# A change to a kernel

A Trainium2 kernel in raw Bass. Each change is traced through the code before it is run; then its result is given, and at the end why.

## The inputs

From the reference program:

~~~python
D_MODEL = 1024
BATCH = 1
SEQ = 2048
DEPTH = 1
N_MIXERS = 2
ATTN_HEADS = 16
ATTN_KV_HEADS = 2
ATTN_HEAD_DIM = 64
WINDOW = 128
BLOCK = 128
ATTN_QKV_WIDTH = (ATTN_HEADS + 2 * ATTN_KV_HEADS) * ATTN_HEAD_DIM
MLSTM_HEADS = 8
MLSTM_QK_DIM = 64
MLSTM_V_DIM = 128
CHUNK = 64
MLSTM_IN_WIDTH = MLSTM_HEADS * (2 * MLSTM_QK_DIM + 2 * MLSTM_V_DIM) + 2 * MLSTM_HEADS
D_FF = 2816
CONV_WIDTH = 3
PLE_DIM = 256
LN_EPS = 1e-5
ALPHA = (2.0 * DEPTH) ** 0.25
BETA = (8.0 * DEPTH) ** -0.25
kernel_name = "hybrid_swa_sink_mlstm_convffn_deepnorm"
N_ATTN_LAYERS = _n_layers_of(0)
N_MLSTM_LAYERS = _n_layers_of(1)
_drawn_inputs = setup_inputs
def setup_inputs(seed: int = 0) -> dict:
    key = jax.random.key(seed)
    ks = jax.random.split(key, 24)
    nrm = lambda k, shape: jax.random.normal(k, shape, jnp.float32)
    NA, NM = N_ATTN_LAYERS, N_MLSTM_LAYERS
    f_bias = jnp.broadcast_to(jnp.linspace(3.0, 6.0, MLSTM_HEADS, dtype=jnp.float32), (NM, MLSTM_HEADS))
    mlstm_b_gates = jnp.concatenate(
        [0.1 * nrm(ks[8], (NM, MLSTM_HEADS)), f_bias + 0.1 * nrm(ks[9], (NM, MLSTM_HEADS))], axis=-1)
    return {
        "x": nrm(ks[0], (BATCH, SEQ, D_MODEL)),
        "p": nrm(ks[1], (DEPTH, BATCH, SEQ, PLE_DIM)),
        "attn_w_qkv": nrm(ks[2], (NA, D_MODEL, ATTN_QKV_WIDTH)) * D_MODEL ** -0.5,
        "attn_b_qkv": 0.02 * nrm(ks[3], (NA, ATTN_QKV_WIDTH)),
        "attn_sinks": 0.5 * nrm(ks[4], (NA, ATTN_HEADS)),
        "attn_w_o": nrm(ks[5], (NA, ATTN_HEADS * ATTN_HEAD_DIM, D_MODEL)) * (ATTN_HEADS * ATTN_HEAD_DIM) ** -0.5 * BETA,
        "mlstm_w_in": nrm(ks[6], (NM, D_MODEL, MLSTM_IN_WIDTH)) * D_MODEL ** -0.5,
        "mlstm_b_gates": mlstm_b_gates,
        "mlstm_w_out": nrm(ks[7], (NM, MLSTM_HEADS * MLSTM_V_DIM, D_MODEL)) * (MLSTM_HEADS * MLSTM_V_DIM) ** -0.5 * BETA,
        "ln1_g": 1.0 + 0.02 * nrm(ks[10], (DEPTH, D_MODEL)),
        "ln1_b": 0.02 * nrm(ks[11], (DEPTH, D_MODEL)),
        "ffn_w_up": nrm(ks[12], (DEPTH, D_MODEL, 2 * D_FF)) * D_MODEL ** -0.5,
        "ffn_conv_w": nrm(ks[13], (DEPTH, CONV_WIDTH, 2 * D_FF)) * CONV_WIDTH ** -0.5,
        "ffn_conv_b": 0.02 * nrm(ks[14], (DEPTH, 2 * D_FF)),
        "ffn_w_down": nrm(ks[15], (DEPTH, D_FF, D_MODEL)) * D_FF ** -0.5 * BETA,
        "ple_w": nrm(ks[16], (DEPTH, PLE_DIM, D_MODEL)) * PLE_DIM ** -0.5,
        "ple_gate_w": nrm(ks[17], (DEPTH, D_MODEL, D_MODEL)) * D_MODEL ** -0.5,
        "ple_gate_b": 0.02 * nrm(ks[18], (DEPTH, D_MODEL)),
        "ln2_g": 1.0 + 0.02 * nrm(ks[19], (DEPTH, D_MODEL)),
        "ln2_b": 0.02 * nrm(ks[20], (DEPTH, D_MODEL)),
    }
def setup_inputs(seed=0):
    import zlib
    import numpy as np
    out = dict(_drawn_inputs(seed))
    spreads = {}
    factors = {'attn_b_qkv': 5.879,
     'attn_sinks': 5.822,
     'ln1_g': 2.987,
     'ln1_b': 2.894,
     'ffn_conv_b': 6.984,
     'ple_gate_b': 64.0,
     'ln2_g': 8.07,
     'ln2_b': 8.379}
    for name, (base, spread) in spreads.items():
        noise = np.random.default_rng([zlib.crc32(name.encode()), seed]).standard_normal(out[name].shape)
        drawn = base * np.exp(spread * noise) if base else spread * noise
        out[name] = __import__('jax').numpy.asarray(drawn.astype(out[name].dtype))
    for name, factor in factors.items():
        out[name] = (out[name] * factor).astype(out[name].dtype)
    return out
~~~

## The kernel

This version passes the check below. Parts that the changes do not touch are left out, as marked.

~~~python
from contextlib import ExitStack
import concourse.bass as bass
from concourse import mybir
F32 = mybir.dt.float32
F32R = mybir.dt.float32r
ALU = mybir.AluOpType
ACT = mybir.ActivationFunctionType
P = 128
SEQ, D = 2048, 1024
HEADS, KV, HD = 16, 2, 64
FF, PLE = 2816, 256
T = 1024
NCH = SEQ // T
TT = T // P
KT = D // P
HALF = 512
PAIRS = HEADS // KV
NF = FF // P
GROUPS = NF // 2
ALPHA = 2.0 ** 0.25
EPS = 1e-5
MASKED = -1e30
U_K, U_V, U_Q, U_O, U_P, U_G, U_F = 0, 1, 2, 10, 18, 20, 28
UNITS = U_F + 3 * NF
RAW_COUNT = (1 + 10 + (UNITS - 12) // 2, 1 + (UNITS - 12) // 2)
def build(nc, x, p, w_qkv, b_qkv, sinks, w_o, ln1_g, ln1_b, w_up, conv_w, conv_b, w_down,
          ple_w, gate_w, gate_b, ln2_g, ln2_b, out):
    x_v = x.rearrange("b (c t p) d -> (b c) p t d", t=TT, p=P)
    p_v = p.rearrange("l b (c t p) d -> (l b c) p t d", t=TT, p=P)
    out_v = out.rearrange("b (c t p) d -> (b c) t p d", t=TT, p=P)
    wqkv_v = w_qkv.rearrange("l (k p) n -> (l p) k n", p=P)
    wo_v = w_o.rearrange("l (two k p) n -> l two p k n", two=KV, p=HD)
    wup_v = w_up.rearrange("l (k p) n -> (l p) k n", p=P)
    wdn_v = w_down.rearrange("l (f p) n -> (l p) f n", p=P)
    wg_v = gate_w.rearrange("l (k p) n -> (l p) k n", p=P)
    wp_v = ple_w.rearrange("l (k p) n -> (l p) k n", p=P)
    with ExitStack() as ctx:
        base = 16512
        ctx.enter_context(nc.sbuf_tensor("arena", [P, (nc.sbuf_usable_end - base) // 4 - 16], F32))
        taken = [base]
        def at(name, shape, dt, offset):
            return nc.alloc_sbuf_tensor_at(name, shape, dt, offset=offset)
        def room(nbytes):
            o = taken[0]
            taken[0] += (nbytes + 31) // 32 * 32
            assert taken[0] <= nc.sbuf_usable_end
            return o
        def small(name, shape, dt=F32):
            n = 4
            for s in shape[1:]:
                n *= s
            return at(name, shape, dt, room(n))
        r1 = room(8 * KT * T)
        xT = [at(f"xT{i}", [P, KT, T], F32R, r1 + 4 * KT * T * i) for i in range(2)]
        r2 = room(8 * KT * T)
        oT = [at(f"oT{i}", [P, PAIRS, T], F32R, r2 + 4 * PAIRS * T * i) for i in range(2)]
# ... lines 57 to 65 left out
        g2_b = at("g2_b", [P, D], F32, r2 + 16384)
        b2_b = at("b2_b", [P, D], F32, r2 + 20480)
        gate_bb = at("gate_bb", [P, D], F32, r2 + 24576)
        half_tmp = at("half_tmp", [P, 2, HALF], F32, r2 + 28672)
# ... lines 70 to 114 left out
        mv = small("mv", [P, TT, 2])
        rstd = small("rstd", [P, TT, 1])
        mhalf = small("mhalf", [P, 1])
        ysum = small("ysum", [P, TT, 1])
        nmean = small("nmean", [P, TT, 1])
        ysq = small("ysq", [P, TT, 1])
        ps = [ctx.enter_context(nc.psum_tensor(f"ps{i}", [P, HALF], F32)) for i in range(8)]
        def sem(name):
            return ctx.enter_context(nc.semaphore(name))
        raw_in = [sem("raw_in0"), sem("raw_in1")]
        w_hi, w_lo, rows_done = sem("w_hi"), sem("w_lo"), sem("rows_done")
        waited = sem("waited")
        const_in, const_ok, turned, cols_ok = sem("const_in"), sem("const_ok"), sem("turned"), sem("cols_ok")
        x_in_ok = [sem("x_in_ok0"), sem("x_in_ok1"), sem("x_in_ok2")]
        x_turned, x_hi, x_lo = sem("x_turned"), sem("x_hi"), sem("x_lo")
        k_ps, k_sum, k_hi, k_lo = sem("k_ps"), sem("k_sum"), sem("k_hi"), sem("k_lo")
        v_ps, v_sum, v_turned, v_ok, masks_ok = sem("v_ps"), sem("v_sum"), sem("v_turned"), sem("v_ok"), sem("masks_ok")
        q_ps, q_sum, q_hi, q_lo = sem("q_ps"), sem("q_sum"), sem("q_hi"), sem("q_lo")
        qk_done, logits_ok, sink_arg, exp_done = sem("qk_done"), sem("logits_ok"), sem("sink_arg"), sem("exp_done")
        rden_ok, prob_ok, prob_turned = sem("rden_ok"), sem("prob_ok"), sem("prob_turned")
        probT_ok = [sem("probT_ok0"), sem("probT_ok1")]
        pv_done, o_hi, o_lo, kv_kept = sem("pv_done"), sem("o_hi"), sem("o_lo"), sem("kv_kept")
        y_in, wo_ps, wo_acc, z_ok = sem("y_in"), sem("wo_ps"), sem("wo_acc"), sem("z_ok")
        gate_in, prod_half, act_hi_half, act_half = (sem("gate_in"), sem("prod_half"), sem("act_hi_half"),
                                                     sem("act_half"))
        p_in_ok, p_turned, p_hi, p_lo = sem("p_in_ok"), sem("p_turned"), sem("p_hi"), sem("p_lo")
        ple_ps, ple_ok, ln1_in, ln2_in = sem("ple_ps"), sem("ple_ok"), sem("ln1_in"), sem("ln2_in")
        z_turned, x1_sum, x1_hi, x1_lo, x1_rows = (sem("z_turned"), sem("x1_sum"), sem("x1_hi"),
                                                   sem("x1_lo"), sem("x1_rows"))
        gate_ps, gate_sum, gate_sig, gate_acc = sem("gate_ps"), sem("gate_sum"), sem("gate_sig"), sem("gate_acc")
        ln1_var, ln1_rstd = sem("ln1_var"), sem("ln1_rstd")
        up_ps, h_ok, conv_g, conv_done, gelu_ok = (sem("up_ps"), sem("h_ok"), sem("conv_g"),
                                                   sem("conv_done"), sem("gelu_ok"))
        prod_ok, act_hi, act_lo = sem("prod_ok"), sem("act_hi"), sem("act_lo")
        down_ps, down_acc = sem("down_ps"), sem("down_acc")
        y_done, y_summed, ln2_mean, ln2_sq = sem("y_done"), sem("y_summed"), sem("ln2_mean"), sem("ln2_sq")
        ln2_scaled, ln2_rstd, ln2_ok, ln2_ok_last, stored = (sem("ln2_scaled"), sem("ln2_rstd"), sem("ln2_ok"),
                                                           sem("ln2_ok_last"), sem("stored"))
        CREDIT = {"w_lo": 1, "up_ps": 3, "q_sum": 2, "q_lo": 2, "qk_done": 5, "logits_ok": 1,
                  "pv_done": 2, "o_lo": 2, "act_lo": 1, "h_ok": 4, "conv_done": 1, "down_ps": 1,
                  "down_acc": 4, "stored": 1}
        CR = CREDIT
        def raw_of(u):
            return 0 if u == 0 or 2 <= u <= 11 else (1 if u == 1 else (u + 1) % 2)
        def raw_turn(u):
            if u < 2:
                return 0
            if u <= 11:
                return u - 1
            return 11 + (u - 13) // 2 if raw_of(u) == 0 else 1 + (u - 12) // 2
        def slot_of(u):
            if u < U_O:
                return u % 2
            if u < U_P:
                return (u - U_O) % 4
            if u < U_F:
                return (u - U_P) % 4
            return (0, 1, 0, 1)[u - U_F] if u < U_F + 4 else (0, 1, 2, 3, 0, 1)[(u - U_F - 4) % 6] if u < UNITS - 2 \
                else 2 + u % 2
        def split(slot):
            return wst[slot]
        def as_k(w):
            return w[:, :].rearrange("p (k m) -> p k m", k=KT)
        def as_2(w):
            return w[:, :].rearrange("p (k n) -> p k n", k=2)
        def wait_apart(eng, s, value):
            eng.wait_ge(s, value)
            eng.sem_inc(waited, 1)
        def f32(ap):
            return ap.bitcast(F32)
        block = ctx.enter_context(nc.Block())
        @block.sync
        def _(sp):
            def stationary(u, wv, col, w_lo_least):
                r = raw_of(u)
                wait_apart(sp, w_lo, w_lo_least)
                d = as_k(raw[r])
                sp.dma_start(d[:, 0:4, :], wv[:, 0:4, bass.ds(col, P)]).then_inc(raw_in[r], 16)
                sp.dma_start(d[:, 4:8, :], wv[:, 4:8, bass.ds(col, P)]).then_inc(raw_in[r], 16)
            def queries(j, w_lo_least):
                wait_apart(sp, w_lo, w_lo_least)
                d = as_k(raw[0])
                for h in range(2):
                    sp.dma_start(d[:, :, h * HD:(h + 1) * HD],
                                 wqkv_v[:, :, bass.ds((j + h * PAIRS) * HD, HD)]).then_inc(raw_in[0], 16)
            def moving_rows(u, wv, k, h, w_lo_least):
                r = raw_of(u)
                wait_apart(sp, w_lo, w_lo_least)
                for i in range(2):
                    sp.dma_start(raw[r][:, i * HALF:(i + 1) * HALF],
                                 wv[:, k + i, h * HALF:(h + 1) * HALF]).then_inc(raw_in[r], 16)
            def out_rows(i, w_lo_least):
                r = raw_of(U_O + i)
                h, k = i // 4, 2 * (i % 4)
                wait_apart(sp, w_lo, w_lo_least)
                for a in range(2):
                    sp.dma_start(as_2(raw[r])[a * HD:(a + 1) * HD, :, :],
                                 wo_v[0, a, :, k:k + 2, h * HALF:(h + 1) * HALF]).then_inc(raw_in[r], 16)
            def down_rows(u, f, w_lo_least):
                r = raw_of(u)
                wait_apart(sp, w_lo, w_lo_least)
                for i in range(2):
                    sp.dma_start(raw[r][:, i * HALF:(i + 1) * HALF],
                                 wdn_v[:, f, i * HALF:(i + 1) * HALF]).then_inc(raw_in[r], 16)
            with sp.Fori(0, NCH) as c:
# ... lines 220 to 257 left out
                sp.dma_start(g2_b[:, :], ln2_g[0, :].partition_broadcast(P)).then_inc(ln2_in, 16)
                sp.dma_start(b2_b[:, :], ln2_b[0, :].partition_broadcast(P)).then_inc(ln2_in, 16)
                with sp.Fori(1, GROUPS) as g:
                    n = n0 + U_F + 4 + (g - 1) * 6
# ... lines 262 to 271 left out
        def _(pe):
            pe.sem_inc(up_ps, CR["up_ps"])
            pe.sem_inc(qk_done, CR["qk_done"])
            pe.sem_inc(pv_done, CR["pv_done"])
            pe.sem_inc(down_ps, CR["down_ps"])
            def mm3(o, a, b, start, stop):
                pe.matmul(o, a[0], b[0], start=start, stop=False, skip_group_check=True)
                pe.matmul(o, a[0], b[1], start=False, stop=False, skip_group_check=True)
                return pe.matmul(o, a[1], b[0], start=False, stop=stop, skip_group_check=True)
            pe.wait_ge(const_ok, 3)
            pe.wait_ge(const_in, 16 * 8)
            for i, n in enumerate((88, 88, 26)):
                pe.transpose(ps[i][:, 0:n], rows[0:n, i, :], ident[0:n, 0:n]).then_inc(turned, 1)
            def x_turn(c, n):
                h, k = n // 8, n % 8
                if n in (0, 4, 8):
                    pe.wait_ge(x_in_ok[n // 4], (c + 1) * 16)
                if n >= 6:
                    pe.wait_ge(x_lo, c * 16 + n - 5)
                for i in range(4):
                    last = pe.transpose(ps[(4, 5, 6, 7, 0, 1)[n % 6]][:, i * P:(i + 1) * P],
                                        x_in[:, 4 * h + i, k * P:(k + 1) * P], ident[:, :])
                last.then_inc(x_turned, 1)
# ... lines 295 to 307 left out
            def project_v(c):
                w = split(slot_of(U_V))
                pe.wait_ge(w_lo, c * UNITS + U_V + 1 + CR["w_lo"])
                for h in range(2):
                    for k in range(KT):
                        last = mm3(ps[4 + h][:, :], [as_k(w[i])[:, k, :] for i in range(2)],
                                   [xT[i][:, k, h * HALF:(h + 1) * HALF] for i in range(2)], k == 0, k == KT - 1)
                    last.then_inc(v_ps, 1)
            def v_turn(c):
                for h in range(2):
                    pe.wait_ge(v_sum, c * 2 + h + 1)
                    for i in range(4):
                        last = pe.transpose(ps[6 + h][:, i * P:(i + 1) * P],
                                            v_tmp[:, (4 * h + i) * P:(4 * h + i + 1) * P], ident[:, :])
                    last.then_inc(v_turned, 1)
            def pair(c, j, par, q, qk, pv, other=None):
                J = c * PAIRS + j
                w = split((par + 1) % 2)
                for b in range(TT):
# ... lines 327 to 360 left out
                    if pv:
# ... lines 362 to 369 left out
                        last.then_inc(pv_done, 1)
            def rows_part(c, u, lhs, kk, k, tiles, first, last_k, done, before=None):
                w = split(slot_of(u))
                for t in tiles:
                    if before:
                        before(t)
                    last = mm3(ps[t][:, :], [lhs[i][:, k, t * P:(t + 1) * P] for i in range(2)],
                               [as_2(w[i])[:, kk, :] for i in range(2)], first, last_k)
                    if last_k:
                        last.then_inc(done, 1)
                return last
            def rows_unit(c, u, lhs, k0, a, first, last_k, done, before=None, between=None):
                pe.wait_ge(w_lo, c * UNITS + u + 1 + CR["w_lo"])
                for kk in range(2):
                    if between:
                        between(k0 + kk)
                    last = rows_part(c, u, lhs, kk, k0 + kk, range(4 * a, 4 * a + 4), first and kk == 0,
                                     last_k and kk == 1, done, before if kk == 0 else None)
                if a == 1 and not last_k:
                    last.then_inc(rows_done, 1)
            def up(c, f, F):
                for a in range(2):
                    w = split(a)
                    pe.wait_ge(w_lo, f["w"] + a)
                    for h in range(2):
                        pe.wait_ge(h_ok, F * 4 + a * 2 + h - 3 + CR["h_ok"])
                        for k in range(KT):
                            last = mm3(ps[2 * a + h][:, :], [as_k(w[i])[:, k, :] for i in range(2)],
                                       [xT[i][:, k, h * HALF:(h + 1) * HALF] for i in range(2)],
                                       k == 0, k == KT - 1)
                        last.then_inc(up_ps, 1)
            def down(c, g, wl, last_group=False):
# ... lines 402 to 405 left out
                G = (c * GROUPS + g) * 16
# ... lines 407 to 416 left out
            with pe.Fori(0, NCH) as c:
# ... lines 418 to 437 left out
                def first_units(b):
                    k = b // 2
                    rows_part(c, U_O + k // 2, oT, k % 2, k, (2 * (b % 2), 2 * (b % 2) + 1), k == 0, False, wo_ps)
                pair(c, 8, 0, False, False, True, first_units)
                for i in range(2):
                    rows_unit(c, U_O + i, oT, 2 * i, 1, i == 0, False, wo_ps,
                              lambda t: pe.wait_ge(o_lo, (c + 1) * 2 * PAIRS + CR["o_lo"] - (t < 7)) if i == 0 else None)
                pe.wait_ge(o_lo, (c + 1) * 2 * PAIRS + CR["o_lo"])
                for a in range(2):
                    for i in range(2, 4):
                        rows_unit(c, U_O + i, oT, 2 * i, a, False, i == 3, wo_ps)
                for a in range(2):
                    for i in range(4):
                        rows_unit(c, U_O + 4 + i, oT, 2 * i, a, i == 0, i == 3, wo_ps,
                                  (lambda t: pe.wait_ge(wo_acc, c * 16 + t + 1)) if i == 0 else None)
                    if a == 0:
                        pe.wait_ge(p_in_ok, (c + 1) * 16)
# ... lines 455 to 464 left out
                        def before(t):
                            if h == 0 and t >= 4:
                                pe.wait_ge(wo_acc, c * 16 + 8 + t + 1)
                            if h == 1:
                                pe.wait_ge(ple_ok, c * 16 + t + 1)
                        rows_unit(c, U_P + h, pT, 0, a, True, True, ple_ps, before)
                def x1_turn(n):
                    h, k = n // 8, n % 8
                    if n < 4:
                        pe.wait_ge(ple_ok, c * 16 + 12 + n + 1)
                    else:
                        pe.wait_ge(x1_sum, c * 16 + n - 3)
                    if k == 0:
                        pe.wait_ge(z_ok, c * 8 + 4 * h + 4)
                    for i in range(4):
                        last = pe.transpose(ps[4 + n % 4][:, i * P:(i + 1) * P],
                                            y[:, 4 * h + i, k * P:(k + 1) * P], ident[:, :])
                    last.then_inc(z_turned, 1)
                for n in range(4):
                    x1_turn(n)
                def turn_between(k):
                    if k > 0:
                        for n in ([3 + k] if k <= 4 else [2 * k - 2, 2 * k - 1]):
                            x1_turn(n)
                    pe.wait_ge(x1_lo, c * 16 + k + 1)
# ... lines 490 to 512 left out
                def group(g):
                    w = c * UNITS + (g - 1) * 6 + U_F + 4 + 1 + CR["w_lo"]
                    up(c, {"w": w}, c * NF + g * 2)
                    down(c, g - 1, w + 3)
                    up(c, {"w": w + 4}, c * NF + g * 2 + 1)
# ... lines 518 to 521 left out
        def _(sc):
# ... lines 523 to 534 left out
            sc.sem_inc(stored, CR["stored"])
            def high(c, u, turn, freed):
                r = raw_of(u)
                sc.wait_ge(raw_in[r], (turn + 1) * 32)
                if freed is not None:
                    sc.wait_ge(*freed)
                sc.activation(split(slot_of(u))[0][:, :], raw[r][:, :], ACT.Copy).then_inc(w_hi, 1)
            def high_of(c, u, freed):
                high(c, u, c * RAW_COUNT[raw_of(u)] + raw_turn(u), freed)
            def up_used(F, a):
                return up_ps, F * 4 + a * 2 + 2 + CR["up_ps"]
            def down_used(G):
                return down_ps, (G + 1) * 16 + CR["down_ps"]
            def rows_used(c, u):
                if U_P <= u < U_G:
                    return ple_ps, c * 16 + (u - U_P + 1) * 8
                i, s, a = (u - U_O, wo_ps, 0) if u < U_P else (u - U_G, gate_ps, 6)
                return (s, c * 16 + (i // 4 + 1) * 8) if i % 4 == 3 else (rows_done, c * 12 + a + i - i // 4 + 1)
            def copy(o, i):
                return sc.activation(o, i, ACT.Copy)
            def pair(c, j, par, q, qk, pv):
                J = c * PAIRS + j
# ... lines 557 to 577 left out
            def q_high(J, half):
                m = J * 2 + half
                sc.wait_ge(q_sum, m + 1 + CR["q_sum"])
                sc.wait_ge(qk_done, (J - 1) * 8 + half * 4 + 4 + CR["qk_done"])
                copy(qT[0][:, half * HALF:(half + 1) * HALF], q_tmp[:, half * HALF:(half + 1) * HALF]).then_inc(q_hi, 1)
            def out_high(J, j, g):
                sc.wait_ge(pv_done, J * 8 + 4 * g + 4 + CR["pv_done"])
                copy(oT[0][:, j, g * HALF:(g + 1) * HALF], ps[6 + g][:, :]).then_inc(o_hi, 1)
            def exps(J, b):
                sc.wait_ge(logits_ok, J * 8 + b + 1 + CR["logits_ok"])
                for h in range(2):
                    sc.activation(logit[:, b, h, :], logit[:, b, h, :], ACT.Exp, bias=negm[:, b, h:h + 1],
                                  scale=-1.0, accum_out=den[:, b, h:h + 1])
                if b % 2 == 1:
                    sc.wait_ge(sink_arg, J * 4 + b // 2 + 1)
                    sc.activation(esink[:, b - 1:b + 1, :], smx[:, b - 1:b + 1, :], ACT.Exp).then_inc(exp_done, 1)
            with sc.Fori(0, NCH) as c:
# ... lines 595 to 616 left out
                sc.wait_ge(kv_kept, c + 1)
                high_of(c, U_O + 2, None)
                high_of(c, U_O + 3, None)
                for i in range(4, 8):
                    high_of(c, U_O + i, rows_used(c, U_O + i - 4))
# ... lines 622 to 636 left out
                def sigmoids(h, a):
                    for t in range(4 * a, 4 * a + 4):
                        sc.wait_ge(gate_sum, c * 16 + h * 8 + t + 1)
                        sc.activation(gate[:, t, :], gate[:, t, :], ACT.Sigmoid).then_inc(gate_sig, 1)
# ... lines 641 to 649 left out
                def copy_h(F, a):
                    for h in range(2):
                        sc.wait_ge(up_ps, F * 4 + a * 2 + h + 1 + CR["up_ps"])
                        if a == 0 and h == 0:
                            sc.wait_ge(conv_done, F + CR["conv_done"])
                        copy(hb[:, a, 2 + h * HALF:2 + (h + 1) * HALF], ps[2 * a + h][:, :]).then_inc(h_ok, 1)
                def do_gelu(F):
                    sc.wait_ge(conv_g, F + 1)
                    sc.activation(gelu[:, :], conv[:, 0, :], ACT.Gelu_apprx_tanh).then_inc(gelu_ok, 1)
                def do_act(F, s, G):
                    sc.wait_ge(prod_ok, F + 1)
                    sc.wait_ge(down_ps, G * 16 + CR["down_ps"])
                    copy(act[0][:, s, :], prod[:, :]).then_inc(act_hi, 1)
                def ffn_high(g, i):
                    u = U_F + 4 + i
                    if i in (2, 3):
                        freed = down_used(c * GROUPS + g - 2)
                    else:
                        freed = up_used(c * NF + 2 * g - (1 if i < 2 else 0), i % 2)
                    high(c, u, c * RAW_COUNT[raw_of(u)] + raw_turn(u) + (g - 1) * 3, freed)
                F = c * NF
# ... lines 671 to 680 left out
                ffn_high(1, 1)
                do_gelu(F + 1)
                do_act(F + 1, 1, c * GROUPS)
                def group(g, last):
                    F = c * NF + g * 2
                    ffn_high(g, 2)
                    ffn_high(g, 3)
                    copy_h(F, 0)
                    ffn_high(g, 4)
                    copy_h(F, 1)
                    ffn_high(g, 5)
                    do_gelu(F)
                    do_act(F, 0, c * GROUPS + g)
                    if last:
                        high_of(c, UNITS - 2, None)
                        high_of(c, UNITS - 1, None)
                    copy_h(F + 1, 0)
                    if not last:
                        ffn_high(g + 1, 0)
                        copy_h(F + 1, 1)
                        ffn_high(g + 1, 1)
                        do_gelu(F + 1)
                        do_act(F + 1, 1, c * GROUPS + g)
                    else:
                        do_gelu(F + 1)
                        copy_h(F + 1, 1)
                        for s, ok, done in ((slice(0, HALF), prod_half, act_hi_half), (slice(HALF, T), prod_ok, act_hi)):
                            sc.wait_ge(ok, c + 1 if ok is prod_half else F + 2)
                            copy(act[0][:, 1, s], prod[:, s]).then_inc(done, 1)
                with sc.Fori(1, GROUPS - 1) as g:
                    group(g, False)
                group(GROUPS - 1, True)
                def store(t):
                    if t < TT - 1:
                        sc.wait_ge(ln2_ok, c * (TT - 1) + t + 1)
                    else:
                        sc.wait_ge(ln2_ok_last, c + 1)
                    sc.dma_start(out_v[c, t, :, :], y[:, t, :]).then_inc(stored, 16)
                def squares(t):
                    sc.wait_ge(ln2_mean, c * 8 + t + 1)
                    sc.activation(scrap[:, t % 2, :], y[:, t, :], ACT.Square, bias=nmean[:, t, :],
                                  accum_out=ysq[:, t, :]).then_inc(ln2_sq, 1)
                for t in range(TT):
                    sc.wait_ge(y_done, c * 8 + t + 1)
                    sc.activation(y[:, t, :], y[:, t, :], ACT.Copy, accum_out=ysum[:, t, :]).then_inc(y_summed, 1)
                    if t >= 1:
                        squares(t - 1)
                    if t >= 3:
                        store(t - 3)
                squares(TT - 1)
                for t in range(TT - 3, TT):
                    store(t)
            sc.wait_ge(stored, NCH * TT * 16 + CR["stored"])
        @block.vector
        def _(ve):
            ve.sem_inc(q_sum, CR["q_sum"])
            ve.sem_inc(logits_ok, CR["logits_ok"])
            ve.sem_inc(o_lo, CR["o_lo"])
            ve.sem_inc(conv_done, CR["conv_done"])
            ve.sem_inc(down_acc, CR["down_acc"])
            def own():
                ve.drain()
            def copy(o, i):
                return ve.tensor_copy(o, i)
            ve.memset(first[:, :], MASKED)
            ve.memset(h_tail[:, :, :, :], 0.0)
            for i in range(PAIRS):
                for h in range(2):
                    ve.memset(slopes[:, i, h:h + 1], 2.0 ** (-8.0 * (i + h * PAIRS + 1) / HEADS))
            for i in range(2):
                ve.wait_ge(turned, i + 1)
                for a in range(2):
                    ve.tensor_copy(cw[:, :, :, 2 * i + a].rearrange("p f g -> p g f"),
                                   ps[i][:, 44 * a:44 * a + 44].rearrange("p (g f) -> p g f", g=2)).then_inc(cols_ok, 1 if a else 0) \
                        if a else ve.tensor_copy(cw[:, :, :, 2 * i + a].rearrange("p f g -> p g f"),
                                                 ps[i][:, 44 * a:44 * a + 44].rearrange("p (g f) -> p g f", g=2))
            ve.wait_ge(turned, 3)
            copy(cols[:, :], ps[2][:, 0:26]).then_inc(cols_ok, 1)
            own()
            ve.tensor_scalar(nsink_b[:, :, :], sink_b[:, :, :], -1.0, None, ALU.mult)
            ve.tensor_scalar(bq8[:, :], cols[:, 16:24], HD ** -0.5, None, ALU.mult)
            def q_add(J, j, half):
                m = J * 2 + half
                ve.wait_ge(q_lo, m - 1 + CR["q_lo"])
                ve.wait_ge(q_ps, m + 1)
                ve.tensor_scalar(q_tmp[:, half * HALF:(half + 1) * HALF], ps[2 + half][:, :], HD ** -0.5,
                                 bq8[:, bass.ds(j, 1)], ALU.mult, ALU.add).then_inc(q_sum, 1)
            def out_low(J, j, g):
                ve.wait_ge(o_hi, J * 2 + g + 1)
                ve.tensor_tensor(oT[1][:, j, g * HALF:(g + 1) * HALF], ps[6 + g][:, :],
                                 f32(oT[0][:, j, g * HALF:(g + 1) * HALF]), ALU.subtract).then_inc(o_lo, 1)
            def inverse(J, g):
                s = slice(2 * g, 2 * g + 2)
                ve.wait_ge(exp_done, J * 4 + g + 1)
                ve.tensor_tensor(den[:, s, :], den[:, s, :], esink[:, s, :], ALU.add)
                own()
                ve.reciprocal(rden[:, s, :], den[:, s, :]).then_inc(rden_ok, 1)
            def bias_first(j):
                copy(nslope[:, :], slopes[:, j, :])
                own()
                for h in range(2):
                    ve.scalar_tensor_tensor(bias[:, 0, h, :], negdist[:, :], nslope[:, h:h + 1],
                                            mask[:, 0, :], ALU.mult, ALU.add)
            def bias_rest(j):
                own()
                copy(psink[:, :], sink_b[:, :, j])
                copy(pnsink[:, :], nsink_b[:, :, j])
                for h in range(2):
                    ve.scalar_tensor_tensor(bias[:, 1, h, :], negdist[:, :], nslope[:, h:h + 1],
                                            mask[:, 1, :], ALU.mult, ALU.add)
                own()
            def pair(c, j, par, q, qk, pv, pv2):
                J = c * PAIRS + j
                for b in range(TT):
                    slot = b % 2
                    if pv and slot == 0:
                        ve.wait_ge(prob_turned, (J - 1) * 8 + b + 1)
                        ve.wait_ge(pv_done, (J - 1) * 8 + b - 1 + CR["pv_done"])
                        copy(probT[:, 0, :, :, :].rearrange("p a h q -> p (a h q)"), ps[4][:, :]).then_inc(probT_ok[0], 1)
                    if pv and b == 4:
                        out_low(J - 1, j - 1, 0)
                    if qk:
                        wait_apart(ve, qk_done, J * 8 + b + 1 + CR["qk_done"])
                        for h in range(2):
                            last = ve.tensor_tensor_reduce(logit[:, b, h, :], ps[h][:, 0:2 * P],
                                                           bias[:, min(b, 1), h, :], -1.0, pnsink[:, h:h + 1],
                                                           ALU.add, ALU.min, negm[:, b, h:h + 1])
                        last.then_inc(logits_ok, 1)
                    if b == 0 and qk:
                        q_add(J, j, 1)
                    if pv2 and b == 0:
                        out_low(J - 2, j - 2, 1)
                    if b == 4 and q:
                        q_add(J + 1, j + 1, 0)
                    if b == 2 and q:
                        bias_first(j + 1)
                    if pv and b == 1:
                        inverse(J - 1, 3)
                    if qk and b % 2 == 1:
                        if b > 1:
                            inverse(J, b // 2 - 1)
                        else:
                            own()
                        ve.tensor_tensor(smx[:, b - 1:b + 1, :], negm[:, b - 1:b + 1, :],
                                         psink[:, :].unsqueeze(1).to_broadcast([P, 2, 2]), ALU.add).then_inc(sink_arg, 1)
                if q:
                    bias_rest(j + 1)
            def ln_stats(c, t):
                for h in range(2):
                    ve.bn_stats(stats[:, t % 2, h, :], y[:, t, h * HALF:(h + 1) * HALF])
                own()
                return ve.bn_aggr(mv[:, t, :], stats[:, t % 2, :, :])
            def conv_taps(a, o, n):
                ve.tensor_scalar(conv[:, a, o:o + n], hb[:, a, o + 2:o + n + 2], cwt[:, a, 2:3], cwt[:, a, 3:4],
                                 ALU.mult, ALU.add)
                for w in (1, 0):
                    own()
                    last = ve.scalar_tensor_tensor(conv[:, a, o:o + n], hb[:, a, o + w:o + n + w], cwt[:, a, w:w + 1],
                                                   conv[:, a, o:o + n], ALU.mult, ALU.add)
                return last
            def ffn_tile_last(c, F):
                copy(cwt[:, :, :], cw[:, NF - 1, :, :])
                copy(hb[:, :, 0:2], h_tail[:, NF - 1, :, :])
                own()
                ve.wait_ge(h_ok, F * 4 + 2 + CR["h_ok"])
                conv_taps(0, 0, T).then_inc(conv_g, 1)
                for h in range(2):
                    s = slice(h * HALF, (h + 1) * HALF)
                    ve.wait_ge(h_ok, F * 4 + 3 + h + CR["h_ok"])
                    conv_taps(1, h * HALF, HALF)
                    own()
                    if h == 0:
                        ve.wait_ge(gelu_ok, F + 1)
                        ve.wait_ge(act_lo, F + CR["act_lo"])
                    ve.tensor_tensor(prod[:, s], gelu[:, s], conv[:, 1, s], ALU.mult).then_inc(prod_ok if h else prod_half, 1)
                    if h:
                        copy(h_tail[:, NF - 1, :, :], hb[:, :, T:T + 2]).then_inc(conv_done, 1)
                        ve.wait_ge(act_hi, F + 1)
                    else:
                        ve.wait_ge(act_hi_half, c + 1)
                    ve.tensor_tensor(act[1][:, 1, s], prod[:, s], f32(act[0][:, 1, s]),
                                     ALU.subtract).then_inc(act_lo if h else act_half, 1)
            def ffn_tile(c, f, F, between):
                copy(cwt[:, :, :], cw[:, f, :, :])
                copy(hb[:, :, 0:2], h_tail[:, f, :, :])
                own()
                for a in range(2):
                    ve.wait_ge(h_ok, F * 4 + a * 2 + 2 + CR["h_ok"])
                    last = conv_taps(a, 0, T)
                    if a == 0:
                        last.then_inc(conv_g, 1)
                    else:
                        between(0, 2)
                copy(h_tail[:, f, :, :], hb[:, :, T:T + 2]).then_inc(conv_done, 1)
                own()
                ve.wait_ge(gelu_ok, F + 1)
                ve.wait_ge(act_lo, F + CR["act_lo"])
                ve.tensor_tensor(prod[:, :], gelu[:, :], conv[:, 1, :], ALU.mult).then_inc(prod_ok, 1)
                between(2, 16)
            with ve.Fori(0, NCH) as c:
# ... lines 881 to 886 left out
                for h in range(2):
                    s = slice(h * HALF, (h + 1) * HALF)
                    ve.wait_ge(k_ps, c * 2 + h + 1)
                    ve.tensor_scalar(k_tmp[:, s], ps[2 + h][:, :], cols[:, 24:25], None, ALU.add).then_inc(k_sum, 1)
                for h in range(2):
                    s = slice(h * HALF, (h + 1) * HALF)
# ... lines 893 to 895 left out
                for h in range(2):
                    ve.wait_ge(v_ps, c * 2 + h + 1)
                    ve.tensor_scalar(v_tmp[:, h * HALF:(h + 1) * HALF], ps[4 + h][:, :], cols[:, 25:26], None,
                                     ALU.add).then_inc(v_sum, 1)
                wait_apart(ve, masks_ok, (c + 1) * 5)
                pair(c, -1, 1, True, False, False, False)
# ... lines 902 to 915 left out
                def residual(n):
                    h, t = n // 8, n % 8
                    s = slice(h * HALF, (h + 1) * HALF)
                    ve.wait_ge(wo_ps, c * 16 + n + 1)
                    ve.scalar_tensor_tensor(y[:, t, s], y[:, t, s], ALPHA, ps[t][:, :], ALU.mult,
                                            ALU.add).then_inc(wo_acc, 1)
                def norm(t):
                    ve.wait_ge(ln1_rstd, c * 8 + t + 1)
                    ve.tensor_scalar(y[:, t, :], y[:, t, :], mv[:, t, 0:1], rstd[:, t, :],
                                     ALU.subtract, ALU.mult).then_inc(z_ok, 1)
                def norms(a):
                    for t in range(4 * a, 4 * a + 4):
                        ln_stats(c, t).then_inc(ln1_var, 1)
                        if t > 4 * a:
                            norm(t - 1)
                    norm(4 * a + 3)
                for n in range(12):
                    residual(n)
                for n in range(4):
# ... lines 935 to 937 left out
                    ve.tensor_tensor(pT[1][:, k, s], ps[n][:, :], f32(pT[0][:, k, s]), ALU.subtract).then_inc(p_lo, 1)
                own()
                norms(0)
                for n in range(12, 16):
                    residual(n)
                own()
                norms(1)
                def x1_add(n):
                    ve.wait_ge(z_turned, c * 16 + n + 1)
                    if n >= 2:
                        ve.wait_ge(x1_lo, c * 16 + n - 1)
                    ve.tensor_scalar(half_tmp[:, n % 2, :], ps[4 + n % 4][:, :], cols[:, n % 8:n % 8 + 1],
                                     cols[:, 8 + n % 8:9 + n % 8], ALU.mult, ALU.add).then_inc(x1_sum, 1)
                x1_add(0)
                for n in range(16):
# ... lines 953 to 960 left out
                for h in range(2):
                    s = slice(h * HALF, (h + 1) * HALF)
                    for a in range(2):
                        tiles = range(4 * a, 4 * a + 4)
                        for t in tiles:
                            ve.wait_ge(gate_ps, c * 16 + h * 8 + t + 1)
                            ve.tensor_tensor(gate[:, t, :], ps[t][:, :], gate_bb[:, s], ALU.add).then_inc(gate_sum, 1)
                        for t in tiles:
                            ve.wait_ge(gate_sig, c * 16 + h * 8 + t + 1)
                            ve.tensor_tensor(gate[:, t, :], gate[:, t, :], ple[:, t, s], ALU.mult)
                        own()
                        for t in tiles:
                            ve.wait_ge(x1_rows, c * 8 + t + 1)
                            ve.scalar_tensor_tensor(y[:, t, s], y[:, t, s], ALPHA, gate[:, t, :],
                                                    ALU.mult, ALU.add).then_inc(gate_acc, 1)
                        own()
                def nothing(a, b):
                    pass
                def down_add(g):
                    def some(a, b):
                        for n in range(a, b):
                            t, h = n // 2, n % 2
                            s = slice(h * HALF, (h + 1) * HALF)
                            ve.wait_ge(down_ps, (c * GROUPS + g) * 16 + n + 1 + CR["down_ps"])
                            ve.tensor_tensor(y[:, t, s], y[:, t, s], ps[4 + n % 4][:, :], ALU.add).then_inc(down_acc, 1)
                    return some
                ffn_tile(c, 0, c * NF, nothing)
                ffn_tile(c, 1, c * NF + 1, nothing)
                with ve.Fori(1, GROUPS - 1) as g:
                    ffn_tile(c, g * 2, c * NF + g * 2, down_add(g - 1))
                    ffn_tile(c, g * 2 + 1, c * NF + g * 2 + 1, nothing)
                ffn_tile(c, NF - 2, (c + 1) * NF - 2, down_add(GROUPS - 2))
                ffn_tile_last(c, (c + 1) * NF - 1)
                wait_apart(ve, ln2_in, (c + 1) * 32)
                last_add = down_add(GROUPS - 1)
                def scale(t):
                    ve.wait_ge(ln2_sq, c * 8 + t + 1)
                    ve.scalar_tensor_tensor(y[:, t, :], y[:, t, :], nmean[:, t, :], g2_b[:, :],
                                            ALU.add, ALU.mult).then_inc(ln2_scaled, 1)
                for t in range(TT):
                    last_add(2 * t, 2 * t + 2)
                    own()
                    ve.sem_inc(y_done, 1)
                    if t >= 2:
                        scale(t - 2)
                scale(TT - 2)
                scale(TT - 1)
                own()
                ve.wait_ge(ln2_rstd, c + 1)
                ve.scalar_tensor_tensor(y[:, TT - 1, :], y[:, TT - 1, :], rstd[:, TT - 1, :], b2_b[:, :],
                                        ALU.mult, ALU.add).then_inc(ln2_ok_last, 1)
        @block.gpsimd
        def _(gp):
            gp.sem_inc(w_lo, CR["w_lo"])
            gp.sem_inc(q_lo, CR["q_lo"])
            gp.sem_inc(act_lo, CR["act_lo"])
            gp.memset(mhalf[:, :], -0.5)
            gp.memset(ident[:, :], 0.0).then_inc(const_ok, 1)
            for i in range(2):
                gp.memset(f32(kT[i][:, 0:P]), 0.0)
            gp.memset(v[:, 0, :], 0.0).then_inc(const_ok, 1)
            gp.wait_ge(const_ok, 2)
            gp.affine_select(out=ident[:, :], in_=ident[:, :], compare_op=ALU.not_equal, fill=1.0, base=0,
                             pattern=[[-1, P]], channel_multiplier=1).then_inc(const_ok, 1)
            def low_of(c, u):
                r, w = raw_of(u), split(slot_of(u))
                gp.wait_ge(w_hi, c * UNITS + u + 1)
                gp.tensor_tensor(w[1][:, :], raw[r][:, :], f32(w[0][:, :]), ALU.subtract).then_inc(w_lo, 1)
            def q_low(J, half):
                s = slice(half * HALF, (half + 1) * HALF)
                gp.wait_ge(q_hi, J * 2 + half + 1)
                gp.tensor_tensor(qT[1][:, s], q_tmp[:, s], f32(qT[0][:, s]), ALU.subtract).then_inc(q_lo, 1)
            def inverse_deviation(c, t, var_ok):
                wait_apart(gp, var_ok, c * 8 + t + 1)
                gp.tensor_scalar(rstd[:, t, :], mv[:, t, 1:2], EPS, None, ALU.add)
                gp.drain()
                return gp.tensor_tensor(rstd[:, t, :], rstd[:, t, :], mhalf[:, :], ALU.pow)
            def normalise(J, g):
                gp.wait_ge(rden_ok, J * 4 + g + 1)
                for b in (2 * g, 2 * g + 1):
                    gp.tensor_tensor(logit[:, b, :, :], logit[:, b, :, :],
                                     rden[:, b, :].unsqueeze(2).to_broadcast([P, 2, 2 * P]), ALU.mult).then_inc(prob_ok, 1)
            def pair(c, j, par, q, qk, pv):
                J = c * PAIRS + j
# ... lines 1045 to 1058 left out
            with gp.Fori(0, NCH) as c:
                for u in (U_K, U_V):
                    low_of(c, u)
                gp.wait_ge(cols_ok, 3)
                wait_apart(gp, stored, c * TT * 16 + CR["stored"])
                gp.iota(negdist[:, :], pattern=[[1, 2 * P]], base=-P, channel_multiplier=-1,
                        allow_small_or_imprecise_dtypes=True).then_inc(masks_ok, 1)
# ... lines 1066 to 1072 left out
                wait_apart(gp, masks_ok, c * 5 + 4)
                gp.tensor_scalar(mask[:, 0, 0:P], mask[:, 0, 0:P], first[:, :], None, ALU.add).then_inc(masks_ok, 1)
                for u in (U_Q, U_Q + 1):
                    low_of(c, u)
# ... lines 1077 to 1094 left out
                for t in range(TT):
                    if t % 4 == 0:
                        gp.wait_ge(z_turned, c * 16 + 2 * t + 8)
                    gp.tensor_tensor(y[:, t, :], y[:, t, :], g1_b[:, :], ALU.mult)
                    gp.drain()
                    gp.tensor_tensor(y[:, t, :], y[:, t, :], b1_b[:, :], ALU.add).then_inc(x1_rows, 1)
                    if t >= 4:
                        low_of(c, U_G + t)
                low_of(c, U_F)
                low_of(c, U_F + 1)
                def act_low(F, s):
                    gp.wait_ge(act_hi, F + 1)
                    gp.tensor_tensor(act[1][:, s, :], prod[:, :], f32(act[0][:, s, :]), ALU.subtract).then_inc(act_lo, 1)
                def ffn_low(g, i):
                    u = U_F + 4 + i
                    w = split(slot_of(u))
                    gp.wait_ge(w_hi, c * UNITS + U_F + 4 + (g - 1) * 6 + i + 1)
                    gp.tensor_tensor(w[1][:, :], raw[raw_of(u)][:, :], f32(w[0][:, :]), ALU.subtract).then_inc(w_lo, 1)
                F = c * NF
                low_of(c, U_F + 2)
                low_of(c, U_F + 3)
                act_low(F, 0)
                ffn_low(1, 0)
                ffn_low(1, 1)
                act_low(F + 1, 1)
                def group(g, last):
                    F = c * NF + g * 2
                    for i in range(2, 6):
                        ffn_low(g, i)
                    act_low(F, 0)
                    if last:
                        low_of(c, UNITS - 2)
                        low_of(c, UNITS - 1)
                    else:
                        ffn_low(g + 1, 0)
                        ffn_low(g + 1, 1)
                        act_low(F + 1, 1)
                with gp.Fori(1, GROUPS - 1) as g:
                    group(g, False)
                group(GROUPS - 1, True)
                def mean(t):
                    wait_apart(gp, y_summed, c * 8 + t + 1)
                    gp.tensor_scalar(nmean[:, t, :], ysum[:, t, :], -1.0 / D, None, ALU.mult).then_inc(ln2_mean, 1)
                def deviation(t):
                    wait_apart(gp, ln2_sq, c * 8 + t + 1)
                    gp.tensor_scalar(rstd[:, t, :], ysq[:, t, :], 1.0 / D, EPS, ALU.mult, ALU.add)
                    gp.drain()
                    return gp.tensor_tensor(rstd[:, t, :], rstd[:, t, :], mhalf[:, :], ALU.pow)
                def shift(t):
                    wait_apart(gp, ln2_scaled, c * 8 + t + 1)
                    gp.tensor_scalar(y[:, t, :], y[:, t, :], rstd[:, t, :], None, ALU.mult)
                    gp.drain()
                    gp.tensor_tensor(y[:, t, :], y[:, t, :], b2_b[:, :], ALU.add).then_inc(ln2_ok, 1)
                for t in range(TT):
                    mean(t)
                    if t >= 1:
                        deviation(t - 1)
                        gp.drain()
                    if t >= 2:
                        shift(t - 2)
                deviation(TT - 1).then_inc(ln2_rstd, 1)
                shift(TT - 2)
_INS = ["x", "p", "attn_w_qkv", "attn_b_qkv", "attn_sinks", "attn_w_o", "ln1_g", "ln1_b", "ffn_w_up", "ffn_conv_w",
        "ffn_conv_b", "ffn_w_down", "ple_w", "ple_gate_w", "ple_gate_b", "ln2_g", "ln2_b"]
def kernel(**inputs):
    import numpy as np
    import concourse.bacc as bacc
    from concourse.bass_utils import run_bass_kernel_spmd
    nc = bacc.Bacc("TRN2", target_bir_lowering=False, num_devices=1)
    arrays, args = {}, []
    for name in _INS:
        a = np.ascontiguousarray(inputs[name])
        arrays[f"in_{name}"] = a
        args.append(nc.dram_tensor(f"in_{name}", a.shape, mybir.dt.from_np(a.dtype), kind="ExternalInput").ap())
    args.append(nc.dram_tensor("result", (1, SEQ, D), F32, kind="ExternalOutput").ap())
    build(nc, *args)
    r = run_bass_kernel_spmd(nc, [arrays], core_ids=[0])
    return r.results[0]["result"]
~~~

## The check

Each version is built for the chip and then run in the instruction-level simulator with its race detector on. The run must end, and the outputs must be finite and agree with the reference within bounds. A version can fail by a data race, a semaphore race, a deadlock, NaN or inf, wrong values, a read of memory that it has not written, or a refusal by the build. The simulator fills memory that was never written with NaN and refuses most reads of bytes that still belong to an earlier tile.

## Change 1, to the kernel above

~~~diff
--- before.py
+++ after.py
@@ -20,6 +20,8 @@
 ALPHA = 2.0 ** 0.25
 EPS = 1e-5
 MASKED = -1e30
+LN2_POOL = (0, 2, 4)
+LN2_DVE = tuple(t for t in range(TT) if t not in LN2_POOL)
 U_K, U_V, U_Q, U_O, U_P, U_G, U_F = 0, 1, 2, 10, 18, 20, 28
 UNITS = U_F + 3 * NF
 RAW_COUNT = (1 + 10 + (UNITS - 12) // 2, 1 + (UNITS - 12) // 2)
@@ -148,8 +150,8 @@
         prod_ok, act_hi, act_lo = sem("prod_ok"), sem("act_hi"), sem("act_lo")
         down_ps, down_acc = sem("down_ps"), sem("down_acc")
         y_done, y_summed, ln2_mean, ln2_sq = sem("y_done"), sem("y_summed"), sem("ln2_mean"), sem("ln2_sq")
-        ln2_scaled, ln2_rstd, ln2_ok, ln2_ok_last, stored = (sem("ln2_scaled"), sem("ln2_rstd"), sem("ln2_ok"),
-                                                           sem("ln2_ok_last"), sem("stored"))
+        ln2_scaled, ln2_rstd, ln2_part = sem("ln2_scaled"), sem("ln2_rstd"), sem("ln2_part")
+        ln2_ok_pool, ln2_ok_dve, stored = sem("ln2_ok_pool"), sem("ln2_ok_dve"), sem("stored")
         CREDIT = {"w_lo": 1, "up_ps": 3, "q_sum": 2, "q_lo": 2, "qk_done": 5, "logits_ok": 1,
                   "pv_done": 2, "o_lo": 2, "act_lo": 1, "h_ok": 4, "conv_done": 1, "down_ps": 1,
                   "down_acc": 4, "stored": 1}
@@ -711,10 +713,8 @@
                     group(g, False)
                 group(GROUPS - 1, True)
                 def store(t):
-                    if t < TT - 1:
-                        sc.wait_ge(ln2_ok, c * (TT - 1) + t + 1)
-                    else:
-                        sc.wait_ge(ln2_ok_last, c + 1)
+                    ok, tiles = (ln2_ok_pool, LN2_POOL) if t in LN2_POOL else (ln2_ok_dve, LN2_DVE)
+                    sc.wait_ge(ok, c * len(tiles) + tiles.index(t) + 1)
                     sc.dma_start(out_v[c, t, :, :], y[:, t, :]).then_inc(stored, 16)
                 def squares(t):
                     sc.wait_ge(ln2_mean, c * 8 + t + 1)
@@ -997,18 +997,20 @@
                     ve.wait_ge(ln2_sq, c * 8 + t + 1)
                     ve.scalar_tensor_tensor(y[:, t, :], y[:, t, :], nmean[:, t, :], g2_b[:, :],
                                             ALU.add, ALU.mult).then_inc(ln2_scaled, 1)
-                for t in range(TT):
-                    last_add(2 * t, 2 * t + 2)
+                def finish(t):
+                    ve.wait_ge(ln2_rstd, c * 8 + t + 1)
+                    ve.scalar_tensor_tensor(y[:, t, :], y[:, t, :], rstd[:, t, :], b2_b[:, :],
+                                            ALU.mult, ALU.add).then_inc(ln2_ok_dve, 1)
+                for t in range(TT + 3):
+                    if t < TT:
+                        last_add(2 * t, 2 * t + 2)
                     own()
-                    ve.sem_inc(y_done, 1)
-                    if t >= 2:
+                    if t < TT:
+                        ve.sem_inc(y_done, 1)
+                    if t - 3 in LN2_DVE:
+                        finish(t - 3)
+                    if 2 <= t < TT + 2:
                         scale(t - 2)
-                scale(TT - 2)
-                scale(TT - 1)
-                own()
-                ve.wait_ge(ln2_rstd, c + 1)
-                ve.scalar_tensor_tensor(y[:, TT - 1, :], y[:, TT - 1, :], rstd[:, TT - 1, :], b2_b[:, :],
-                                        ALU.mult, ALU.add).then_inc(ln2_ok_last, 1)
         @block.gpsimd
         def _(gp):
             gp.sem_inc(w_lo, CR["w_lo"])
@@ -1139,21 +1141,25 @@
                     wait_apart(gp, ln2_sq, c * 8 + t + 1)
                     gp.tensor_scalar(rstd[:, t, :], ysq[:, t, :], 1.0 / D, EPS, ALU.mult, ALU.add)
                     gp.drain()
-                    return gp.tensor_tensor(rstd[:, t, :], rstd[:, t, :], mhalf[:, :], ALU.pow)
+                    gp.tensor_tensor(rstd[:, t, :], rstd[:, t, :], mhalf[:, :], ALU.pow).then_inc(ln2_rstd, 1)
+                def times_rstd(t):
+                    wait_apart(gp, ln2_scaled, c * 8 + t + 1)
+                    wait_apart(gp, ln2_rstd, c * 8 + t + 1)
+                    gp.tensor_scalar(y[:, t, :], y[:, t, :], rstd[:, t, :], None, ALU.mult).then_inc(ln2_part, 1)
                 def shift(t):
-                    wait_apart(gp, ln2_scaled, c * 8 + t + 1)
-                    gp.tensor_scalar(y[:, t, :], y[:, t, :], rstd[:, t, :], None, ALU.mult)
-                    gp.drain()
-                    gp.tensor_tensor(y[:, t, :], y[:, t, :], b2_b[:, :], ALU.add).then_inc(ln2_ok, 1)
+                    gp.wait_ge(ln2_part, c * len(LN2_POOL) + LN2_POOL.index(t) + 1)
+                    gp.tensor_tensor(y[:, t, :], y[:, t, :], b2_b[:, :], ALU.add).then_inc(ln2_ok_pool, 1)
+                steps = [(f, t) for t in LN2_POOL for f in (times_rstd, shift)]
                 for t in range(TT):
                     mean(t)
+                    if t >= 2 and steps:
+                        step, tile = steps.pop(0)
+                        step(tile)
                     if t >= 1:
                         deviation(t - 1)
-                        gp.drain()
-                    if t >= 2:
-                        shift(t - 2)
-                deviation(TT - 1).then_inc(ln2_rstd, 1)
-                shift(TT - 2)
+                deviation(TT - 1)
+                for step, tile in steps:
+                    step(tile)
 _INS = ["x", "p", "attn_w_qkv", "attn_b_qkv", "attn_sinks", "attn_w_o", "ln1_g", "ln1_b", "ffn_w_up", "ffn_conv_w",
         "ffn_conv_b", "ffn_w_down", "ple_w", "ple_gate_w", "ple_gate_b", "ln2_g", "ln2_b"]
 def kernel(**inputs):
~~~

### Trace

1. Hunks in order.
 - Header: `LN2_POOL = (0, 2, 4)` and `LN2_DVE`, which evaluates to (1, 3, 5, 6, 7); `TT` is defined earlier.
 - Semaphores: `ln2_ok` and `ln2_ok_last` go; `ln2_part`, `ln2_ok_pool` and `ln2_ok_dve` come.
 - Scalar `store`: the wait is chosen per tile from the two new semaphores.
 - Vector tail: `finish(t)` over `y`, `rstd`, `b2_b`; the loop runs `TT + 3` steps.
 - GpSimd tail: `deviation` increments `ln2_rstd` for every tile; `shift` is split into `times_rstd` and `shift`, over `y`, `rstd`, `b2_b`, for tiles 0, 2, 4 only.

2. Names and resources. The printed lines use the removed semaphores only in replaced code. The printed semaphore list comes to 88 before and 89 after, against the 256 on the core, of which some are reserved. No memory is added. Hidden lines could in principle name a removed semaphore; nothing printed suggests it. `t - 3 in LN2_DVE` parses as `(t - 3) in LN2_DVE`, as meant.

3. Vector loop by hand. Each step does the add (t < 8), `own()`, `y_done` (t < 8), perhaps a finish, then perhaps a scale.
 - t=0, 1: adds and `y_done` only.
 - t=2: `scale(0)`. t=3: `scale(1)`; tile 0 is not in `LN2_DVE`.
 - t=4: `finish(1)`, `scale(2)`. t=5: `scale(3)`. t=6: `finish(3)`, `scale(4)`. t=7: `scale(5)`.
 - t=8: `finish(5)`, `scale(6)`. t=9: `finish(6)`, `scale(7)`. t=10: `finish(7)`.
 Every tile is scaled once. Tiles 1, 3, 5, 6, 7 are finished once each, in rising order.

4. Does `finish(k)` read `y[:, k, :]` before `scale(k)` has written it? The Vector page warns that the per-op flush does not make a same-engine read-after-write safe. `scale(k)` is issued in step k+2 and `finish(k)` in step k+3 after that step's `own()`, which is `ve.drain()`. For tile 7 the scale is in step 9 and the `own()` of step 10 stands between, because `own()` is outside the `t < TT` test. Tiles 5 and 6 have the drains of steps 8 and 9. This hazard is ruled out for all five.

5. Does `finish(k)` read `rstd[:, k, :]` too early? Its wait is `ln2_rstd, c * 8 + t + 1`. `deviation` now puts `.then_inc(ln2_rstd, 1)` on the pow, the last write of that column. Calls run 0 to 6 inside the loop and 7 after it: 8 per chunk, in tile order, only from this engine. For c=0, k=1 the wait is 2, met by the pow of tile 1; for c=1, k=7 it is 16. The old count of one per chunk has no surviving printed user.

6. GpSimd by hand. `steps` is [times 0, shift 0, times 2, shift 2, times 4, shift 4].
 - t=0: mean 0. t=1: mean 1, deviation 0.
 - t=2: mean 2, times 0, deviation 1. t=3: mean 3, shift 0, deviation 2.
 - t=4: mean 4, times 2, deviation 3. t=5: mean 5, shift 2, deviation 4.
 - t=6: mean 6, times 4, deviation 5. t=7: mean 7, shift 4, deviation 6; then deviation 7. `steps` is empty.
 The removed `gp.drain()` used to stand between the pow and the multiply by `rstd`. `times_rstd` now waits `ln2_rstd >= c*8+t+1`, the completion of the pow itself. The GPSIMD page says consecutive Pool instructions are no barrier, while a wait on the producer's semaphore is. Inside `deviation` the drain between its two ops remains.

7. The removed drain between multiply and add of `shift` is replaced by `ln2_part`: the increment is on the multiply, and the wait is `c*3 + index + 1`, that is 1, 2, 3 and then 4, 5, 6. One producer, rising order. `times_rstd` waits `ln2_scaled` at 1, 3, 5 while Vector increments it for tiles 0 to 7 in order, so value t+1 means tile t is scaled.

8. Can the longer chains close a cycle? Scalar's step t is y_done t, sum t, squares t-1, store t-3.
 - Store 0 (Scalar t=3) needs shift 0, at GpSimd t=3 behind mean 3, which needs sum 3: already issued earlier in Scalar t=3. Times 0 needs scale 0 (Vector step 2), which needs squares 0 (Scalar t=1).
 - Store 1 (t=4) needs finish 1 in Vector step 4, after its fifth `y_done`; it needs deviation 1, GpSimd t=2, on squares 1 (Scalar t=2).
 - Store 2 (t=5) needs shift 2 behind mean 5 (sum 5, same Scalar step) and times 2 on scale 2, Vector step 4, on squares 2 (Scalar t=3).
 - Store 3 (t=6) needs finish 3 in step 6, on deviation 3, GpSimd t=4, on squares 3 (Scalar t=4).
 - GpSimd t=6 times 4 needs scale 4, step 6, behind finish 3, which needs the already issued deviation 3; squares 4 is at Scalar t=5.
 - Store 4 (t=7) needs shift 4 behind mean 7 (sum 7 precedes) and deviation 5 on squares 5 (t=6).
 - Tail: `squares(7)`, then stores 5, 6, 7 need finishes in steps 8, 9, 10, on deviations 5, 6, 7, whose squares all precede those stores.
 Every wait points backward, so no cycle forms in chunk 0. Chunk 1 shifts all counts by whole chunk totals: 8, 5, 3.

9. Does `store` wait the right number? Tile 5 is index 2 in `LN2_DVE`: wait c*5+3, met by finish 5, the third. Tile 4 is index 2 in `LN2_POOL`: c*3+3, met by shift 4. Scalar issues stores in order 0 to 7 and each new semaphore has one producing engine. The increments sit on the final write of the tile.

10. Reuse across chunks. `b2_b` and `g2_b` lie in `oT[0]`'s range. Scalar has waited for all eight final writes before its next-chunk `out_high`, and GpSimd waits on `stored` before its iota. `rstd` is rewritten by `inverse_deviation` after `ln1_var`, which Vector increments much later than `finish` and past drains; GpSimd's own reads in `times_rstd` end in `ln2_part`, waited on. `nmean` is read only by `scale`, as before. Hidden loads into these regions are in omitted lines, not judged; the stores they could depend on still imply completion.

11. Operands. `finish` has the removed tile-7 statement's form: two SBUF tensors and a `[P, 1]` scalar, all starting at partition 0, so the Vector page's differing-quadrant hang condition is not met. The GpSimd ops touch SBUF only. Arithmetic stays (y·rstd)+b2 for every tile, so values agree.

12. Weighing. No fault appears in the printed lines. The riskiest new access is GpSimd's read of `rstd[:, t, :]` in `times_rstd` with the old drain gone; `wait_apart(gp, ln2_rstd, c * 8 + t + 1)` closes it, as `own()` does for Vector's `finish`. The forecast is a pass, with small doubt left to omitted lines.

Verdict before the run: it passes the check (chance of passing: 92 in 100).

### Result

The version passed the check.

## Why change 1 passed

A near version deadlocked:

~~~text
DeadlockException: Deadlock detected!
simulate(): machine quiescent with 6 timeline(s) still parked — deadlock:
  Core 0: PL waits for ACT, ACT waits for PL.
  The program has branches, so an instruction said to be still to come may never run.
  Core 0: PL is stuck at I-7526 (EventSemaphore, just before kernel.py:1139): y_summed (Sem180) is 5 and must be >= 6. ACT I-5025 (Activation, kernel.py:725) adds 1 on each pass of its loop, and ACT is stuck in that loop at I-7747; 7 more instructions would add to it.
[cut]
~~~

From that version to this one:

~~~diff
--- before.py
+++ after.py
@@ -21,5 +21,5 @@
 EPS = 1e-5
 MASKED = -1e30
-LN2_POOL = (0, 1, 3, 5)
+LN2_POOL = (0, 2, 4)
 LN2_DVE = tuple(t for t in range(TT) if t not in LN2_POOL)
 U_K, U_V, U_Q, U_O, U_P, U_G, U_F = 0, 1, 2, 10, 18, 20, 28
~~~

The weak point is Scalar's fixed order, which must fit where GpSimd runs each `shift`. In Scalar's loop, step t issues the sum of tile t, `squares(t - 1)`, then `store(t - 3)`. GpSimd begins step t with `mean(t)`, which waits for that sum, and only then, from step 2 on, pops one entry of `steps`.

With `LN2_POOL = (0, 2, 4)`, shifts 0, 2 and 4 come in GpSimd steps 3, 5 and 7, behind means 3, 5 and 7. Stores 0, 2 and 4 come in Scalar steps 3, 5 and 7, behind the same sums, so the order holds with no step to spare. Tile 1 goes to Vector: the one wait in `finish(1)` is for deviation 1, run in GpSimd step 2.

The near version's `(0, 1, 3, 5)` puts `shift(1)` fourth in `steps`, in GpSimd step 5 behind `mean(5)`. Store 1 stands in Scalar step 4, before the sixth sum. GpSimd waits for that sum, and Scalar for `shift(1)`. This matches "y_summed (Sem180) is 5 and must be >= 6" with "PL waits for ACT, ACT waits for PL". The printed message does not name Scalar's wait; it is likely the `ln2_ok_pool` wait in `store(1)`.

The rule comes from the code: a pooled tile's shift may not stand behind a mean whose sum Scalar issues after that tile's store.

On a chip. No chip run of this version is shown, and a pass in the simulator leaves that open.

The trace in hindsight. The forecast was right. Step 8 decided it, placing "Store 1 (t=4)" on `finish(1)` and each pooled shift behind a mean whose sum precedes the store. Step 10 has one false statement: "`nmean` is read only by `scale`, as before". `squares` also reads it, through `bias=nmean[:, t, :]`, after its `ln2_mean` wait; the outcome is unaffected. Step 12 named the `rstd` read as the riskiest access, which is closed, but the near version broke on the order in step 8. The 88 and 89 semaphores, the loop trips and the wait values recount correctly. Steps 2 and 10 left omitted lines unjudged; the pass settles those doubts for the simulator only.

To carry over. When per-tile work is shared between engines with fixed queue orders, list for each tile the loop step that produces it and the step that waits for it, and check that no producer stands behind a wait on something its consumer's engine issues only later.
